# A change to a kernel

A Trainium2 kernel in raw Bass. Each change is traced through the code before it is run; then its result is given, and at the end why.

## The inputs

From the reference program:

~~~python
D_MODEL = 1024
BATCH = 1
SEQ = 512
DEPTH = 2
N_A_LAYERS = DEPTH // 2
N_B_LAYERS = DEPTH - N_A_LAYERS
EPS = 1e-6
CHUNK = 128
A_WIDTH = 2 * D_MODEL
A_GROUP_WIDTH = 256
A_GROUPS = A_WIDTH // A_GROUP_WIDTH
HEAD_DIM = 128
DILATED_GROUPS = ((128, 1), (512, 4), (2048, 16))
N_GROUPS = len(DILATED_GROUPS)
Q_HEADS_PER_GROUP = D_MODEL // HEAD_DIM
KV_HEADS_PER_GROUP = 2
Q_PER_KV = Q_HEADS_PER_GROUP // KV_HEADS_PER_GROUP
N_Q_HEADS = N_GROUPS * Q_HEADS_PER_GROUP
N_KV_HEADS = N_GROUPS * KV_HEADS_PER_GROUP
B_WIDTH = Q_HEADS_PER_GROUP * HEAD_DIM
BAND = 128
DEPTH_2 = 1
HEAD_DIM_2 = 64
FOX_HEADS = 8
DIFF_HEADS = 4
FOX_WIDTH = FOX_HEADS * HEAD_DIM_2
DIFF_WIDTH = DIFF_HEADS * 2 * HEAD_DIM_2
MIX_WIDTH = FOX_WIDTH + DIFF_WIDTH
IN_WIDTH = 3 * FOX_WIDTH + FOX_HEADS + 3 * DIFF_WIDTH
D_FF = ((8 * D_MODEL // 3 + 255) // 256) * 256
BLOCK_Q = 128
_drawn_inputs = setup_inputs
def setup_inputs(seed=0):
    out = dict(first_inputs(seed))
    for name, value in second_inputs(seed + 1).items():
        if name != "x":
            out[name + "_2"] = value
    return out
def setup_inputs(seed=0):
    import zlib
    import numpy as np
    out = dict(_drawn_inputs(seed))
    spreads = {}
    factors = {'a_ada_b': 8.0,
     'a_norm_g': 4.894,
     'a_sgu_g': 8.0,
     'a_b_spatial': 8.0,
     'kv_ada_b': 8.0,
     'kv_norm_g': 8.0,
     'k_norm_g': 8.0,
     'b_ada_b': 8.0,
     'b_norm_g': 8.0,
     'b_q_norm_g': 8.0,
     'ln1_g_2': 42.424,
     'ln2_g_2': 42.761,
     'b_f_2': 192.487,
     'fox_qk_g_2': 59.235,
     'diff_qk_g_2': 64.0,
     'diff_lam_2': 3.196,
     'diff_norm_g_2': 200.0}
    for name, (base, spread) in spreads.items():
        noise = np.random.default_rng([zlib.crc32(name.encode()), seed]).standard_normal(out[name].shape)
        drawn = base * np.exp(spread * noise) if base else spread * noise
        out[name] = __import__('jax').numpy.asarray(drawn.astype(out[name].dtype))
    for name, factor in factors.items():
        out[name] = (out[name] * factor).astype(out[name].dtype)
    return out
~~~

## The kernel

This version passes the check below. Parts that the changes do not touch are left out, as marked.

~~~python
import math
import numpy as np
import concourse.bass as bass
from concourse import mybir
from concourse.alu_op_type import AluOpType as ALU
F32 = mybir.dt.float32
F32R = mybir.dt.float32r
ACT = mybir.ActivationFunctionType
AX = mybir.AxisListType.X
P = 128
TOK = 512
TB = TOK // P
# ... lines 13 to 23 left out
FF1, FF2 = 16, 6
# ... lines 25 to 37 left out
W_DN2 = W_GU2 + FF2
W_END = W_DN2 + 4
# ... lines 40 to 78 left out
def program(nc, d):
# ... lines 80 to 90 left out
    KB = 1024
# ... lines 92 to 95 left out
    w_raw = [at(f"w_raw{s}", [P, 2048], take(8 * KB)) for s in range(2)]
# ... lines 97 to 109 left out
    w_hi = [at(f"w_hi{s}", [P, 2048], off_whi[s], F32R) for s in range(2)]
    w_lo = [at(f"w_lo{s}", [P, 2048], off_wlo[s], F32R) for s in range(2)]
# ... lines 112 to 228 left out
    def sem(name):
        return nc.alloc_semaphore(name)
# ... lines 231 to 233 left out
    w_loaded = [sem("w_loaded0"), sem("w_loaded1")]
# ... lines 235 to 242 left out
    hi_done, lo_done, lo_half_done = sem("hi_done"), sem("lo_done"), sem("lo_half_done")
    mm_done, acc_freed, v_gelu_done = sem("mm_done"), sem("acc_freed"), sem("v_gelu_done")
    gains_ready, ws_ready = sem("gains_ready"), sem("ws_ready")
    lam_part, lam_exp, lam_ready = sem("lam_part"), sem("lam_exp"), sem("lam_ready")
    sq_ready, sq_added, qsq_ready = sem("sq_ready"), sem("sq_added"), sem("qsq_ready")
    qlo_ready, half_zeroed, half_ready = sem("qlo_ready"), sem("half_zeroed"), sem("half_ready")
    sum_done, ln_done, y0_done, half_done = sem("sum_done"), sem("ln_done"), sem("y0_done"), sem("half_done")
    newton_done, rstd_done = sem("newton_done"), sem("rstd_done")
    gs_done, hx_done, hhi_done, hlo_done = sem("gs_done"), sem("hx_done"), sem("hhi_done"), sem("hlo_done")
    hx_start = sem("hx_start")
    xghi_done, xglo_done, shift_ready = sem("xghi_done"), sem("xglo_done"), sem("shift_ready")
    bias_done, bias_ready, pre_normed = sem("bias_done"), sem("bias_ready"), sem("pre_normed")
    v_sums_done, v_stat_dve, v_stat_act = sem("v_sums_done"), sem("v_stat_dve"), sem("v_stat_act")
    v_staged, mix_done, mix_freed = sem("v_staged"), sem("mix_done"), sem("mix_freed")
    gelu_done, tanh_done, uz_done = sem("gelu_done"), sem("tanh_done"), sem("uz_done")
    y_done, yhi_done, ylo_done = sem("y_done"), sem("yhi_done"), sem("ylo_done")
    qk_done, s_freed, max_done, exp_done = sem("qk_done"), sem("s_freed"), sem("max_done"), sem("exp_done")
    apart_done, spread_done, joint_step, far_ready, far_exp = sem("apart_done"), sem("spread_done"), sem("joint_step"), sem("far_ready"), sem("far_exp")
    p_ready, turn_done, v_placed = sem("p_ready"), sem("turn_done"), sem("v_placed")
    pt_act, pv_done = sem("pt_act"), sem("pv_done")
    z_exp, z_freed, z_part = sem("z_exp"), sem("z_freed"), sem("z_part")
    head_out, ybhi_done, yblo_done = sem("head_out"), sem("ybhi_done"), sem("yblo_done")
    wf_zeroed, wfhi_done, wflo_done, fg_done = sem("wf_zeroed"), sem("wfhi_done"), sem("wflo_done"), sem("fg_done")
    fgate_act, fgate_dve, c_masked_done, dist_scaled = sem("fgate_act"), sem("fgate_dve"), sem("c_masked_done"), sem("dist_scaled")
    cum_stored, c_row_loaded = sem("cum_stored"), sem("c_row_loaded")
# ... lines 268 to 273 stand in the diff
    def norm2(t, mi):
        return N_2 + 4 * t + max(0, t - 1) + mi
    def norm_d(a):
        return N_2 + (8, 13, 18, 19)[a]
    UNITS2 = [(kind, qb) for qb in range(TB) for kind in (2, 0, 1)]
    def ge(eng, semaphore, value):
        if not isinstance(value, int) or value > 0:
            eng.wait_ge(semaphore, value)
    V_CHUNKS = (*range(2, 8), *range(W_KV + 1, W_B, 2), *(W_Q2 + 3 * t + 2 for t in range(4)))
    def weights_at(u, par):
        if isinstance(u, int) and 2 * u + par in V_CHUNKS:
            return wv_hi[par], wv_lo[par]
        return w_hi[par], w_lo[par]
    def next_chunk(u, par):
        return (u, 1) if par == 0 else (u + 1, 0)
    def dilated(tile):
        return tile.rearrange("p (i r) -> p r i", r=4)
    def four(tile):
        return tile.rearrange("p (r i) -> p r i", r=4)
    def natural(tile, b):
        return four(tile)[:, :, 32 * b:32 * b + 32]
    TURNS = [[(0, P), (1, 0), (1, P), (2, 0)], [(2, P), (3, 0), (3, P)]]
    TURNS += [[(c, lo) for c in pair for lo in (2 * P, 3 * P)] for pair in ((0, 1), (2, 3))]
    def s_reads(u):
        before = sum(2 if kind == 2 else 1 for kind, qb in UNITS2[:u])
        return before, before % 2
    block = nc.Block()
    with block:
        @block.sync
        def _(sp):
            weights, ada_weights = d["weights"], d["ada"]
            def load(u, par, used=2048):
                src = weights[bass.ds(2 * u + par, 1), :, 0:used].rearrange("a p n -> p (a n)")
                sp.lower_ap_dma(src)
                ge(sp, lo_done, 2 * u + par - 3)
                sp.dma_start(w_raw[par][:, 0:used], src).then_inc(w_loaded[par], 16)
            def ada_row(k):
                src = ada_weights[bass.ds(k, 1), :, :].rearrange("a p n -> p (a n)")
                sp.lower_ap_dma(src)
                return src
            def ada_v_loads(u, par):
                for e in range(UNITS_V):
                    k = 2 * UNITS_V * u + UNITS_V * par + e
                    src = ada_row(k)
                    if isinstance(u, int) and k < UNITS_V:
                        sp.wait_ge(up_done, 12)
                    else:
                        sp.wait_ge(ada_done, k - 3)
                    sp.dma_start(ada_v[e][:, :], src).then_inc(ada_v_loaded[e], 16)
            def ada_loads(u, par):
                for e in range(UNITS_UZ):
                    k = 2 * UNITS_UZ * u + UNITS_UZ * par + e + FIRST_UZ_UNIT
                    src = ada_row(k)
                    if not (isinstance(u, int) and k < FIRST_UZ_UNIT + 2):
                        sp.wait_ge(ada_done, k - 1)
                    sp.dma_start(ada_raw[e][:, :], src).then_inc(ada_loaded[e], 16)
            def ada_out_loads(u, par):
                for e in range(UNITS_OUT):
                    k = 2 * UNITS_OUT * u + UNITS_OUT * par + e + FIRST_OUT_UNIT
                    src = ada_row(k)
                    if isinstance(u, int) and par == 0:
                        sp.wait_ge(ada_done, FIRST_OUT_UNIT - 1 + min(e, 1))
                        if e == 2:
                            sp.wait_ge(mix_done, AT)
                    else:
                        sp.wait_ge(ada_done, k - 3)
                    sp.dma_start(ada_out[e][:, :], src).then_inc(ada_out_loaded[e], 16)
            def ada_up_load(kt):
                if kt >= UP:
                    sp.wait_ge(up_done, 2 * (kt - UP) + 2)
                sp.dma_start(ada_up[kt % UP][:, :, :].rearrange("p e k -> p (e k)"), d["ada_first"][kt]).then_inc(ada_up_loaded[kt % UP], 16)
            sp.dma_start(c_in[:, :], d["c"]).then_inc(c_loaded, 16)
            for half in range(2):
                sp.dma_start(x[:, 4 * half:4 * half + 4, :], d["x"][:, 4 * half:4 * half + 4, :]).then_inc(x_loaded[half], 16)
            sp.dma_start(vecs[:, :], d["vecs"]).then_inc(vecs_loaded, 16)
            def first_load(half):
                for par in range(2):
                    part = slice(1024 * half, 1024 * half + 1024)
                    sp.dma_start(w_first[par][:, 4 * half:4 * half + 4, :].rearrange("p k n -> p (k n)"), weights[par][:, part])\
# ... lines 353 to 360 left out
            for par in range(2):
                load(1, par)
            ada_v_loads(0, 0)
            sp.dma_start(csil[1][:, :], d["c_2"][0].partition_broadcast(P)).then_inc(c2_loaded, 16)
            sp.dma_start(consts[:, :], d["tiles"]).then_inc(consts_loaded, 16)
            sp.dma_start(ws_t[:, :, :], d["spatial"]).then_inc(ws_loaded, 16)
            sp.dma_start(lam_rows[:, :], d["diff_lam_2"][0].rearrange("a b -> (a b)").partition_broadcast(P)).then_inc(small_loaded, 16)
            sp.dma_start(bf_col[:, :], d["b_f_2"].rearrange("a h -> h a")).then_inc(small_loaded, 16)
            sp.dma_start(wf_raw[:, :, :], d["forget"]).then_inc(small_loaded, 16)
            sp.dma_start(b_sp[:, :, :], d["a_b_spatial"][0].rearrange("g t -> (g t)").partition_broadcast(P)
                         .rearrange("p (g t) -> p g t", g=GROUPS)).then_inc(small_loaded, 16)
            load(2, 0)
            ada_v_loads(0, 1)
            load(2, 1)
            ada_v_loads(1, 0)
            ada_v_loads(1, 1)
            with sp.Fori(3, W_UZ // 2 + 1) as u:
                for par in range(2):
                    load(u, par)
                    ada_v_loads(u - 1, par)
            for par in range(2):
                load(W_UZ // 2 + 1, par)
                ada_loads(0, par)
            with sp.Fori(W_UZ // 2 + 2, W_OUTA // 2 + 1) as u:
                for par in range(2):
                    load(u, par)
                    ada_loads(u - W_UZ // 2 - 1, par)
            for par in range(2):
                load(W_OUTA // 2 + 1, par)
                ada_out_loads(0, par)
            with sp.Fori(W_OUTA // 2 + 2, W_KV // 2 + 1) as u:
                for par in range(2):
                    load(u, par)
                    ada_out_loads(u - W_OUTA // 2 - 1, par)
            for w in range(W_KV + 2, W_KV + 6):
                load(*divmod(w, 2))
            sp.wait_ge(acc_freed, 2 * W_KV - 12)
            for r in range(4):
                for b in range(4):
                    sp.dma_start(v_b[32 * r:32 * r + 32, b, 0:256], v_turn[32 * b:32 * b + 32, r, :]).then_inc(v_placed, 16)
            with sp.Fori(W_KV // 2 + 3, W_Q2 // 2) as u:
                for par in range(2):
                    load(u, par)
            with sp.Fori(W_Q2 // 2, W_DN2 // 2) as u:
# ... lines 405 to 411 stand in the diff
            sp.wait_ge(stored, 16 * KT)
        @block.gpsimd
        def _(pool):
            def stage(j, par):
                ge(pool, mix_done, j - 1)
                nc.gpsimd.tensor_tensor(v_stage[par][:, :, :], v[:, :, bass.ds(j * P, P)],
                                        v_stat[:, 5, :].unsqueeze(2).broadcast_to([P, TB, P]), ALU.mult).then_inc(v_staged, 1)
            def sum_squares(k, total, tile):
                for m in range(1, KT - 1):
                    pool.wait_ge(sq_ready, 8 * k + m + 1)
                    if m > 1:
                        pool.wait_ge(sq_added, 6 * k + m - 1)
                    nc.gpsimd.tensor_tensor(total, tile(0) if m == 1 else total, tile(m), ALU.add).then_inc(sq_added, 1)
            nc.gpsimd.memset(one_row[:, :], 1.0).then_inc(one_ready, 1)
            nc.gpsimd.memset(idle[:, :].bitcast(F32), 0.0).then_inc(idle_ready, 1)
            nc.gpsimd.memset(half_r[:, :].bitcast(F32), 0.0).then_inc(half_zeroed, 1)
            nc.gpsimd.memset(eps_tile[:, :], EPS)
            nc.gpsimd.memset(ones_r[:, :].bitcast(F32), 1.0).then_inc(ones_ready, 1)
            pool.wait_ge(half_zeroed, 1)
            pool.wait_ge(ones_ready, 1)
            for e in range(2):
                if e:
                    pool.wait_ge(half_ready, 1)
                part = slice(64 * e, 64 * e + 64)
                nc.gpsimd.memset(half_r[part, part].bitcast(F32), 1.0).then_inc(half_ready, 1)
            pool.wait_ge(half_ready, 2)
            pool.wait_ge(v_stat_dve, 3)
            stage(0, 0)
            stage(1, 1)
            with pool.Fori(1, AT // 2) as i:
                for par in range(2):
                    stage(2 * i + par, par)
            sum_squares(1, sq_sum[:, :], lambda m: sq_a[m % 2][:, :])
            def quarters(m):
                pool.wait_ge(exp_done, 4 * m + 4)
                ge(pool, spread_done, m)
                stats = row_stat[:, 0, :, :].rearrange("p k n -> p (k n)").unsqueeze(1).broadcast_to([P, 4, 16])
                nc.gpsimd.tensor_tensor(row_apart[:, :, :], stats, own_quarter.unsqueeze(2).broadcast_to([P, 4, 16]), ALU.mult).then_inc(apart_done, 1)
            pool.wait_ge(blocks_loaded, 16)
            for m in range(QH):
                quarters(m)
            pool.wait_ge(pv_done, 4 * QH)
            nc.gpsimd.memset(wf_hi[:, :, :].bitcast(F32), 0.0).then_inc(wf_zeroed, 1)
# ... lines 455 to 460 stand in the diff
            def to_hi(u, par, used=2048):
                act.wait_ge(w_loaded[par], 16 * u)
                if not (isinstance(u, int) and 2 * u + par == 2):
                    act.wait_ge(mm_done, 4 * u + 2 * par - 2)
                nc.scalar.activation(weights_at(u, par)[0][:, 0:used], w_raw[par][:, 0:used], ACT.Copy).then_inc(hi_done, 1)
            def rstd_start(k, total, count, whole=False):
                act.wait_ge(sum_done, k + 1)
                ge(act, rstd_done if whole else newton_done, k)
                nc.scalar.activation(y0[:, :], total, ACT.Ln, scale=1.0 / count, bias=eps_col).then_inc(ln_done, 1)
                act.wait_ge(ln_done, k + 1)
                nc.scalar.activation(y0[:, :], y0[:, :], ACT.Exp, scale=-0.5).then_inc(y0_done, 1)
                act.wait_ge(y0_done, k + 1)
                if not whole:
                    act.wait_ge(rstd_done, k)
                nc.scalar.activation(y0_half[:, :], y0[:, :], ACT.Square, scale=math.sqrt(0.5 / count)).then_inc(half_done, 1)
            def square(src, hi, full, bias=0.0):
                nc.scalar.activation(hi[:, :], src[:, :], ACT.Square, bias=bias)
                nc.scalar.activation(full[:, :], src[:, :], ACT.Square, bias=bias).then_inc(qsq_ready, 1)
            def h_round(e, shift, dilate, kts=range(KT), h=h_hi):
                for kt in kts:
                    act.wait_ge(hx_done, 8 * e + kt + 1)
                    src, dst = hx[kt % 2][:, :], h[:, kt, :]
                    nc.scalar.activation(four(dst) if dilate else dst, dilated(src) if dilate else src, ACT.Identity,
                                         bias=mods[:, shift + kt:shift + kt + 1]).then_inc(hhi_done, 1)
            def x_round(i, m, dilate=False):
                act.wait_ge(gs_done, (1, 3, 4)[i])
                if dilate:
                    nc.scalar.activation(four(h_hi[:, m, :]), dilated(x[:, m, :]), ACT.Identity, scale=gscale[:, m:m + 1]).then_inc(xghi_done, 1)
                else:
                    nc.scalar.activation(xg_hi[:, m, :], x[:, m, :], ACT.Identity, scale=gscale[:, m:m + 1]).then_inc(xghi_done, 1)
# ... lines 491 to 503 left out
            for kt in range(KT):
                if kt == KT - 1:
                    to_hi(1, 0)
# ... lines 507 to 509 left out
                nc.scalar.activation(h_full[:, kt, :], x_n[:, kt, :], ACT.Identity, bias=shift, scale=gain).then_inc(hx_done, 1)
                act.wait_ge(hx_done, kt + 1)
                nc.scalar.activation(h_hi[:, kt, :], h_full[:, kt, :], ACT.Copy).then_inc(hhi_done, 1)
# ... lines 513 to 531 left out
            to_hi(1, 1)
# ... lines 533 to 535 left out
            to_hi(2, 0)
            v_chunk(1, 0)
            v_chunk(1, 1)
            for u in range(2, W_UZ // 2):
                for par in range(2):
                    to_hi(*next_chunk(u, par))
# ... lines 542 to 544 left out
            nc.scalar.activation(v_stat[:, 1, :], v_stat[:, 0, :], ACT.Ln, scale=1.0 / AW, bias=eps_col).then_inc(v_stat_act, 1)
            act.wait_ge(v_stat_act, 1)
            nc.scalar.activation(v_stat[:, 2, :], v_stat[:, 1, :], ACT.Exp, scale=-0.5).then_inc(v_stat_act, 1)
            act.wait_ge(v_stat_act, 2)
            nc.scalar.activation(v_stat[:, 3, :], v_stat[:, 2, :], ACT.Square, scale=math.sqrt(0.5 / AW)).then_inc(v_stat_act, 1)
            act.wait_ge(lam_part, 2)
            nc.scalar.activation(lam_two[:, :], lam_two[:, :], ACT.Exp).then_inc(lam_exp, 1)
            def uz_pair(u):
                j = 2 * u - W_UZ
                for par in range(2):
                    to_hi(*next_chunk(u, par))
# ... lines 556 to 560 left out
                    nc.scalar.activation(tanh_z[:, :], G[2 * par + 1][:, :], ACT.Tanh, scale=0.5).then_inc(tanh_done, 1)
                    act.wait_ge(y_done, j + par + 1)
                    nc.scalar.activation(y_hi[:, j + par, :], mixed[par][:, :], ACT.Copy).then_inc(yhi_done, 1)
# ... lines 564 to 569 left out
            for m in range(KT):
                to_hi(*divmod(W_OUTA + m + 1, 2))
                if m == KT - 1:
                    to_hi(W_KV // 2, 1)
# ... lines 574 to 577 left out
            to_hi(W_KV // 2 + 1, 0)
# ... lines 579 to 582 left out
            to_hi(W_KV // 2 + 1, 1)
            rstd_start(N_K, NB[:, :], P, True)
            rstd_start(N_K + 1, NB[:, :], P)
            for c in range(1, NKV // 2):
                u = W_KV // 2 + c
                for par in range(2):
                    tiles = (4 * c + 2 * par - 4, 4 * c + 2 * par - 3)
                    if (c, par) != (1, 0):
                        to_hi(*next_chunk(u, par))
# ... lines 592 to 602 left out
            def head(n, p, mho, attend, project):
# ... lines 604 to 607 left out
                def z_start():
                    act.wait_ge(mm_done, 2 * w0)
                    act.wait_ge(acc_freed, 2 * w0 - 17)
                    nc.scalar.activation(z_t[:, :], G[1][:, :], ACT.Exp, scale=-1.0).then_inc(z_exp, 1)
                    if not (isinstance(n, int) and n < 3):
                        act.wait_ge(head_out, n - 2)
                    nc.scalar.activation(z_b[1 - p][:, :], G[1][:, :], ACT.Copy).then_inc(z_freed, 1)
# ... lines 615 to 624 left out
                def turn_copy(m, c):
# ... lines 626 to 628 left out
                    nc.scalar.activation(p_t[c % 2][:, 0:width], (T0, T1)[c % 2][:, 0:width], ACT.Copy).then_inc(pt_act, 1)
# ... lines 630 to 640 left out
                if project:
                    to_hi(u0, 1)
                else:
                    to_hi(*divmod(W_OUTB + 1, 2))
# ... lines 645 to 654 left out
                if project:
                    squares(1)
                    rstd_start(k + 1, NB[:, :], P)
                    to_hi(u0 + 1, 0)
# ... lines 659 to 664 left out
            def out_round(n, p, mho):
                act.wait_ge(head_out, n - 1)
                nc.scalar.activation(yb_hi[:, mho + 4 * p, :], yb[:, :], ACT.Copy).then_inc(ybhi_done, 1)
# ... lines 668 to 676 left out
            for c in range(4):
                if c < 3:
                    to_hi(*divmod(W_OUTB + c + 2, 2))
                else:
                    act.wait_ge(wf_zeroed, 2)
                    act.wait_ge(small_loaded, 64)
                    nc.scalar.activation(wf_hi[:, :, 0:8], wf_raw[:, :, :], ACT.Copy).then_inc(wfhi_done, 1)
                for m in (2 * c, 2 * c + 1):
                    if m == KT - 1:
                        to_hi(*divmod(W_Q2 + 1, 2))
# ... lines 687 to 701 left out
            nc.scalar.activation(gate_exp[:, :], gate_abs[:, :], ACT.Exp, scale=-1.0).then_inc(fgate_act, 1)
            to_hi(*divmod(W_Q2 + 2, 2))
# ... lines 704 to 709 left out
            def turn2_copy(n):
                act.wait_ge(turn2_done, n + 1)
                width = (UNITS2[n % 12][1] + 1) * P
                nc.scalar.activation(pt_2[n % 3][:, 0:width], T0[:, 0:width], ACT.Copy).then_inc(pt2_done, 1)
            def fox_round(a):
                act.wait_ge(pv2_done, 12 * a + 12)
                nc.scalar.activation(m_hi[:, a, :], AD[:, :], ACT.Copy).then_inc(mhi_done, 1)
# ... lines 717 to 721 left out
            def diff_round(a):
                act.wait_ge(rstd_done, norm_d(a) + 1)
                nc.scalar.activation(m_hi[:, 4 + a, :], d_out[:, :], ACT.Copy).then_inc(mhi_done, 1)
# ... lines 725 to 734 left out
            to_hi(*divmod(W_Q2 + 3, 2))
# ... lines 736 to 738 left out
            for t in range(1, 5):
# ... lines 740 to 742 left out
                for u in range(12):
# ... lines 744 to 746 left out
                    if project and u == 8:
                        to_hi(*divmod(w0 + 3, 2))
# ... lines 749 to 752 left out
                    for e in range(sets):
                        ex = nc.scalar.activation(s_2[n % 3][:, e, 0:width], s_2[n % 3][:, e, 0:width], ACT.Exp, scale=-1.0,
# ... lines 755 to 762 left out
                    if t == 4 and u == 5:
                        to_hi(*divmod(W_OUT2 + 1, 2))
                    if project and u == 1:
                        to_hi(*divmod(w0 + 1, 2))
# ... lines 767 to 775 left out
                    if project and u == 4:
                        to_hi(*divmod(w0 + 2, 2))
# ... lines 778 to 783 left out
            for c in range(4):
                if c < 3:
                    to_hi(*divmod(W_OUT2 + c + 2, 2))
                for m in (2 * c, 2 * c + 1):
                    if m == KT - 1:
                        to_hi(W_GU1 // 2, 1)
# ... lines 790 to 793 left out
            to_hi(W_GU1 // 2 + 1, 0)
            def gate_up(u, f, par, first):
                shifted = isinstance(u, int) and par == 0
                if shifted:
                    act.wait_ge(pre_normed, 4)
                    nc.scalar.activation(tanh_g[0][:, :], pre[0][:, :], ACT.Tanh).then_inc(tanhg_done, 1)
                else:
                    if not isinstance(u, int):
                        to_hi(*next_chunk(u, par))
                    act.wait_ge(mm_done, 4 * u + 2 * par + 1)
                    ge(act, gulo_done, f + first - 1)
                    nc.scalar.activation(tanh_g[par][:, :], G[2 * par][:, :], ACT.Tanh, scale=0.5).then_inc(tanhg_done, 1)
                if shifted:
                    act.wait_ge(pre_normed, 6)
                else:
                    act.wait_ge(acc_freed, 4 * u + 2 * par - 14)
                nc.scalar.activation(gu_hi[:, f, :], gu[par][:, :], ACT.Copy).then_inc(guhi_done, 1)
            for par in range(2):
                gate_up(W_GU1 // 2, par, par, 0)
            with act.Fori(W_GU1 // 2 + 1, W_DN1 // 2) as u:
                for par in range(2):
                    gate_up(u, 2 * (u - W_GU1 // 2) + par, par, 0)
            with act.Fori(W_DN1 // 2, W_GU2 // 2) as u:
                for par in range(2):
                    to_hi(*next_chunk(u, par))
# ... lines 819 to 826 stand in the diff
                return tile.bitcast(F32)
            def stt(out, in0, scalar, in1, op0, op1, **more):
                return nc.vector.scalar_tensor_tensor(out, in0, scalar, in1, op0, op1, **more)
            def to_lo(u, par, used=2048):
                dve.wait_ge(hi_done, 2 * u + par - 1)
                ge(dve, lo_done, 2 * u + par - 2)
                hi, lo = weights_at(u, par)
                nc.vector.tensor_tensor(lo[:, 0:used], w_raw[par][:, 0:used], f32(hi[:, 0:used]), ALU.subtract).then_inc(lo_done, 1)
            def to_lo_half(u, par, half):
                dve.wait_ge(hi_done, 2 * u + par - 1)
                dve.wait_ge(lo_done, 2 * u + par - 2)
                part = slice(1024 * half, 1024 * half + 1024)
                return nc.vector.tensor_tensor(w_lo[par][:, part], w_raw[par][:, part], f32(w_hi[par][:, part]), ALU.subtract)
            def unit(k, tile, cond):
                stt(tile[:, :], tile[:, :], 1.0, csil[cond][:, :], ALU.mult, ALU.mult,
                    accum_out=mods[:, bass.ds(k + FIRST_MODS, 1)]).then_inc(ada_done, 1)
            def ada_v_units(u, par):
                for e in range(UNITS_V):
                    dve.wait_ge(ada_v_loaded[e], 16 * (2 * u + par + 1))
                    unit(2 * UNITS_V * u + UNITS_V * par + e, ada_v[e], 0)
            def ada_units(j, cond):
                for e in range(UNITS_UZ):
# ... lines 849 to 854 left out
            def add_bias(lo, hi):
                dve.wait_ge(ada_done, hi - FIRST_MODS)
                nc.vector.tensor_tensor(mods[:, lo:hi], mods[:, lo:hi], mod_bias[:, lo:hi], ALU.add).then_inc(mods_ready, 1)
            def gain(e, scale, g, have):
                dve.wait_ge(mods_ready, have)
                dve.wait_ge(hx_done, 8 * e)
                stt(gscale[:, :], mods[:, scale:scale + 8], 1.0, vecs[:, g:g + 8], ALU.add, ALU.mult).then_inc(gs_done, 1)
                dve.wait_ge(gs_done, e)
            def rstd_end(k, total, count, rstd=rstd):
                dve.wait_ge(half_done, k + 1)
                stt(y0_half[:, :], total, count * EPS, y0_half[:, :], ALU.add, ALU.mult).then_inc(newton_done, 1)
# ... lines 866 to 874 left out
            def newton(k, count):
                dve.wait_ge(half_done, k + 1)
                stt(y0_half[:, :], NB[:, :], count * EPS, y0_half[:, :], ALU.add, ALU.mult).then_inc(newton_done, 1)
# ... lines 878 to 880 left out
            def shifted(out, acc, shift, gain, seen):
                nc.vector.tensor_scalar(out, acc, shift, gain, ALU.add, ALU.mult).then_inc(pre_normed, 1)
# ... lines 883 to 886 left out
            def x_norm(k, e, first):
# ... lines 888 to 891 left out
                stt(y0_half[:, :], NB[:, :], DM * EPS, y0_half[:, :], ALU.add, ALU.mult).then_inc(newton_done, 1)
# ... lines 893 to 897 left out
            def h_rest(e, kt, shift, dilate, h=(h_hi, h_lo)):
# ... lines 899 to 902 left out
                stt(lo, src, mods[:, shift + kt:shift + kt + 1], hi, ALU.add, ALU.subtract).then_inc(hlo_done, 1)
# ... lines 904 to 923 left out
            def shift_sum(i, n):
                dve.wait_ge(bias_done, i + 1)
                sums = AD[:, 0:2 * n].rearrange("p (h e) -> p h e", e=2)
                nc.vector.tensor_reduce(w_shift[:, 0:n], sums, AX, ALU.add).then_inc(bias_ready, 1)
# ... lines 928 to 933 left out
            def update_x(m, acc, gate, mm, n, dilate=False):
                dve.wait_ge(mm_done, mm)
                xm = dilated(x[:, m, :]) if dilate else x[:, m, :]
                stt(xm, four(acc) if dilate else acc, mods[:, bass.ds(m + gate, 1)], xm, ALU.mult, ALU.add).then_inc(acc_freed, n)
            def up_unit(kt):
# ... lines 939 to 944 left out
                nc.vector.tensor_tensor(mods[:, pair], mods[:, pair], mod_bias[:, pair], ALU.add).then_inc(up_out, 1)
                dve.wait_ge(up_out, kt + 1)
                stt(gscale[:, kt:kt + 1], mods[:, SCALE_A + 2 * kt:SCALE_A + 2 * kt + 1], 1.0, vecs[:, G_A + kt:G_A + kt + 1],
                    ALU.add, ALU.mult).then_inc(gsa_done, 1)
            for i in range(KT // 2):
                dve.wait_ge(sq_ready, 2 * i + 2)
                nc.vector.tensor_tensor(sq_first[2 * i][:, :], sq_first[2 * i][:, :], sq_first[2 * i + 1][:, :], ALU.add)\
# ... lines 952 to 966 left out
            to_lo(1, 0)
# ... lines 968 to 971 left out
            to_lo(1, 1)
# ... lines 973 to 981 left out
            to_lo(2, 0)
            ada_v_units(1, 0)
            ada_v_units(1, 1)
            for u in range(2, W_UZ // 2):
                for par in range(2):
                    to_lo(*next_chunk(u, par))
                    ada_v_units(u, par)
            dve.wait_ge(v_sums_done, 2 * GROUPS)
            nc.vector.tensor_reduce(v_stat[:, 0, :], v_sums[:, :, :], AX, ALU.add).then_inc(v_stat_dve, 1)
            dve.wait_ge(v_stat_act, 3)
            dve.wait_ge(v_stat_dve, 1)
            stt(v_stat[:, 4, :], v_stat[:, 0, :], AW * EPS, v_stat[:, 3, :], ALU.add, ALU.mult).then_inc(v_stat_dve, 1)
# ... lines 994 to 996 left out
            stt(neg_lam[:, :], lam_two[:, 1:2], -LAM_INIT, lam_two[:, 0:1], ALU.add, ALU.subtract).then_inc(lam_ready, 1)
            def uz_pair(u, cond):
                jj = 2 * u - W_UZ
                g = u - W_UZ // 2
                for par in range(2):
                    j = jj + par
                    to_lo(*next_chunk(u, par))
# ... lines 1004 to 1006 left out
                    stt(tanh_z[:, :], tanh_z[:, :], 1.0, G[2 * par + 1][:, :], ALU.add, ALU.mult).then_inc(acc_freed, 2)
# ... lines 1008 to 1011 left out
                    stt(mix, (T0, T1)[par][:, :].rearrange("p (c t) -> p c t", c=TB), vecs[:, bass.ds(j + G_SGU, 1)],
                        b_sp[:, bass.ds(g, 1), :].broadcast_to([P, TB, P]), ALU.mult, ALU.add).then_inc(mix_freed, 1)
# ... lines 1014 to 1031 left out
            for m in range(KT):
                u, par = divmod(W_OUTA + m, 2)
                ada_out_units(m, (0, 1))
                to_lo(*next_chunk(u, par))
# ... lines 1036 to 1039 left out
            to_lo(W_KV // 2, 1)
# ... lines 1041 to 1048 left out
            to_lo(W_KV // 2 + 1, 0)
# ... lines 1050 to 1059 left out
            for par in range(2):
                if par == 1:
                    to_lo(W_KV // 2 + 1, 1)
# ... lines 1063 to 1065 left out
            for c in range(1, NKV // 2):
                u = W_KV // 2 + c
                for par in range(2):
                    tiles = (4 * c + 2 * par - 4, 4 * c + 2 * par - 3)
                    if (c, par) != (1, 0):
                        to_lo(*next_chunk(u, par))
# ... lines 1072 to 1099 left out
            def head(n, p, mh, mho, attend, project):
# ... lines 1101 to 1107 left out
                def z_bound():
                    dve.wait_ge(z_exp, n)
                    nc.vector.tensor_scalar(z_t[:, :], z_t[:, :], FAR, 1.0, ALU.min, ALU.add).then_inc(z_part, 1)
# ... lines 1111 to 1118 left out
                def logits(c):
# ... lines 1120 to 1126 left out
                    stt(s_b[c][:, lo:256], bias_blocks[:, lo:256], slope(0), bank[:, lo:256], ALU.mult, ALU.add)
                    for g in (1, 2):
                        s = slice(P * (g + 1), P * (g + 2))
                        last = stt(s_b[c][:, s], bias_blocks[:, s], slope(g), bank[:, s], ALU.mult, ALU.add)
# ... lines 1131 to 1140 left out
                def joint_max():
# ... lines 1142 to 1146 left out
                    for side in range(2):
                        nc.vector.tensor_reduce(row_stat[:, 1, :, 4 * side:4 * side + 4].rearrange("p k e -> p e k"), spread_by[:, 1 - side], AX, ALU.add).then_inc(joint_step, 1)
# ... lines 1149 to 1153 left out
                def joint_weight():
# ... lines 1155 to 1157 left out
                    nc.vector.tensor_tensor(row_sum[:, :], row_far[:, 0, :], row_far[:, 1, :], ALU.add).then_inc(joint_step, 1)
# ... lines 1159 to 1189 left out
                if first:
                    to_lo(u0, 1)
                if attend:
                    joint_max()
                if project:
                    if not first:
                        to_lo(u0, 1)
# ... lines 1197 to 1224 left out
                if project:
                    if not attend:
                        to_lo(u0 + 1, 0)
# ... lines 1228 to 1230 left out
                    if attend:
                        to_lo(u0 + 1, 0)
                else:
                    z_divide(1, 2)
                    z_gate(2)
                    to_lo(*divmod(W_OUTB + 1, 2))
# ... lines 1237 to 1249 left out
            for c in range(4):
# ... lines 1251 to 1258 left out
                if c < 3:
                    to_lo(*divmod(w + 2, 2))
            x_rest(1, KT - 2)
            to_lo(*divmod(W_Q2 + 1, 2))
# ... lines 1263 to 1270 left out
            nc.vector.tensor_scalar(gate_min[:, :], T0[0:8, :], bf_col[:, :], 0.0, ALU.add, ALU.min).then_inc(fgate_dve, 1)
# ... lines 1272 to 1274 left out
            to_lo(*divmod(W_Q2 + 2, 2))
# ... lines 1276 to 1283 left out
            nc.vector.tensor_tensor_scan(cum[:, :], gate_one[:, :], gate_log[:, :], 0.0, ALU.mult, ALU.add).then_inc(fgate_dve, 1)
# ... lines 1285 to 1297 left out
            def least(out, score, bias, start, value):
                return nc.vector.tensor_tensor_reduce(out, score, bias, -1.0, start, ALU.add, ALU.min, value)
            def mask_rows(a):
                mask = consts[:, K_MASK:K_MASK + P].unsqueeze(1).broadcast_to([P, TB, P])
                for kind in range(2):
                    nc.vector.tensor_tensor(c_masked[2 * a + kind][:, :].rearrange("p (b k) -> p b k", b=TB),
                                            c_row[2 * a + kind].rearrange("p (b k) -> p b k", b=TB), mask, ALU.add)\
                        .then_inc(c_masked_done, 1)
            def logits2(n):
                a, u = divmod(n, 12)
# ... lines 1308 to 1330 left out
            def weights2(n):
                a, u = divmod(n, 12)
# ... lines 1333 to 1342 left out
                else:
# ... lines 1344 to 1346 left out
                    stt(p1, s_2[n % 3][:, 1, 0:width], lam_inv[:, 0:1], p1, ALU.mult, ALU.add).then_inc(p2_ready, 1)
# ... lines 1348 to 1357 left out
            to_lo(*divmod(W_Q2 + 3, 2))
# ... lines 1359 to 1365 left out
            for t in range(1, 5):
# ... lines 1367 to 1369 left out
                for u in range(13):
# ... lines 1371 to 1388 left out
                    if project and u in (2, 12):
                        to_lo(*divmod(w0 + (1 if u == 2 else 3), 2))
# ... lines 1391 to 1402 left out
                    if project and u == 6:
                        to_lo(*divmod(w0 + 2, 2))
# ... lines 1405 to 1408 left out
            to_lo_half(*divmod(W_OUT2 + 1, 2), 0).then_inc(lo_half_done, 1)
            weights2(47)
            to_lo_half(*divmod(W_OUT2 + 1, 2), 1).then_inc(lo_done, 1)
# ... lines 1412 to 1418 left out
            for c in range(4):
# ... lines 1420 to 1424 left out
                if c < 3:
                    to_lo(*divmod(w + 2, 2))
                    x_rest(2, 2 * c)
            x_rest(2, KT - 2)
            to_lo(W_GU1 // 2, 1)
# ... lines 1430 to 1432 left out
            def gate_up_first():
# ... lines 1434 to 1436 left out
                to_lo(W_GU1 // 2 + 1, 0)
                dve.wait_ge(bias_ready, 3)
                dve.wait_ge(acc_freed, 2 * W_GU1 - 14)
                nc.vector.tensor_scalar(pre[0][:, :], pre[0][:, :], w_shift[:, 0:1], 0.5, ALU.add, ALU.mult).then_inc(pre_normed, 1)
                dve.wait_ge(pre_normed, 4)
                dve.wait_ge(tanhg_done, 1)
                stt(tanh_g[0][:, :], tanh_g[0][:, :], 1.0, pre[0][:, :], ALU.add, ALU.mult).then_inc(pre_normed, 1)
                dve.wait_ge(pre_normed, 5)
                stt(gu[0][:, :], pre[1][:, :], w_shift[:, 1:2], tanh_g[0][:, :], ALU.add, ALU.mult).then_inc(pre_normed, 1)
                dve.wait_ge(guhi_done, 1)
                nc.vector.tensor_tensor(gu_lo[:, 0, :], gu[0][:, :], f32(gu_hi[:, 0, :]), ALU.subtract).then_inc(gulo_done, 1)
            def gate_up(u, f, par, first):
                if not isinstance(u, int):
                    to_lo(*next_chunk(u, par))
                dve.wait_ge(tanhg_done, f + first + 1)
                stt(tanh_g[par][:, :], tanh_g[par][:, :], 1.0, G[2 * par][:, :], ALU.add, ALU.mult).then_inc(acc_freed, 1)
                dve.wait_ge(mm_done, 4 * u + 2 * par + 2)
                dve.wait_ge(acc_freed, 4 * u + 2 * par - 15)
                stt(gu[par][:, :], tanh_g[par][:, :], 0.5, G[2 * par + 1][:, :], ALU.mult, ALU.mult).then_inc(acc_freed, 1)
                dve.wait_ge(guhi_done, f + first + 1)
                nc.vector.tensor_tensor(gu_lo[:, f, :], gu[par][:, :], f32(gu_hi[:, f, :]), ALU.subtract).then_inc(gulo_done, 1)
            gate_up_first()
            gate_up(W_GU1 // 2, 1, 1, 0)
            with dve.Fori(W_GU1 // 2 + 1, W_DN1 // 2) as u:
                for par in range(2):
                    gate_up(u, 2 * (u - W_GU1 // 2) + par, par, 0)
            with dve.Fori(W_DN1 // 2, W_GU2 // 2) as u:
                for par in range(2):
                    to_lo(*next_chunk(u, par))
                    update_x(2 * (u - W_DN1 // 2) + par, G[2 * par][:, :], GATE_2, 4 * u + 2 * par + 2, 2)
            with dve.Fori(W_GU2 // 2, W_DN2 // 2) as u:
                for par in range(2):
# ... lines 1469 to 1476 stand in the diff
        def _(pe):
            def mm(out, lhsT, rhs, start, stop):
                return nc.tensor.matmul(out, lhsT, rhs, start=start, stop=stop)
            def split(out, parts, n, pieces):
                for kt in pieces:
                    a_hi, a_lo, b_hi, b_lo = parts(kt)
                    mm(out, a_hi, b_hi, kt == 0, False)
                    mm(out, a_hi, b_lo, False, False)
                    last = mm(out, a_lo, b_hi, False, kt == n - 1)
                return last
            def columns(out, par, half, kts, hi, lo_kt, pieces=None):
                n = 256 if kts <= KT else P
                wh = w_hi[par][:, 0:kts * n].rearrange("p (k n) -> p k n", k=kts)
                wl = w_lo[par][:, 0:kts * n].rearrange("p (k n) -> p k n", k=kts)
                for kt in pieces or range(kts):
                    a_hi, a_lo = wh[:, kt, P * half:P * half + P], wl[:, kt, P * half:P * half + P]
                    mm(out, a_hi, hi[:, kt, :], kt == 0, False)
                    mm(out, a_hi, lo_kt(kt), False, False)
                    last = mm(out, a_lo, hi[:, kt, :], False, kt == kts - 1)
                return last
            def h_lo_of(kt):
                return h_lo[:, kt, :]
# ... lines 1499 to 1503 left out
            def chunk_ready(u, par):
                pe.wait_ge(lo_done, 2 * u + par - 1)
# ... lines 1506 to 1515 left out
            def shift_bias(i, par, halves, kts):
                pe.wait_ge(shift_ready, 2 * i + 2)
                wh = w_hi[par][:, :].rearrange("p (k n) -> p k n", k=KT)
                wl = w_lo[par][:, :].rearrange("p (k n) -> p k n", k=KT)
# ... lines 1520 to 1526 left out
            def raw_chunk(i, w, halves, hi, lo_kt, freed, k, norm, sq=sq):
                chunk_ready(*divmod(w, 2))
# ... lines 1529 to 1555 left out
            def v_pair(u, first=False):
                for par in range(2):
                    chunk_ready(u, par)
# ... lines 1559 to 1590 left out
            def uz_pair(u):
                jj = 2 * u - W_UZ
                for par in range(2):
                    j = jj + par
                    chunk_ready(u, par)
# ... lines 1596 to 1610 left out
            def out_a(u, first=False):
                for par in range(2):
                    m = 2 * u - W_OUTA + par
                    chunk_ready(u, par)
# ... lines 1615 to 1632 left out
            for c in range(NKV // 2):
# ... lines 1634 to 1636 left out
                else:
                    chunk_ready(w // 2, 0)
# ... lines 1639 to 1649 left out
                if c == 0:
                    chunk_ready(w // 2, 1)
# ... lines 1652 to 1660 left out
                chunk_ready(w // 2, 1)
# ... lines 1662 to 1668 left out
            def head(n, p, attend, project, prior):
# ... lines 1670 to 1673 left out
                def piece(mi):
                    if mi % 2 == 0:
                        chunk_ready(u0, mi // 2)
# ... lines 1677 to 1765 left out
            def values(m, q, c):
# ... lines 1767 to 1769 left out
                for n, (tile, lo) in enumerate(TURNS[c]):
                    weights = p_t[c % 2][:, P * n:P * n + P]
                    if c < 2:
                        last = mm(natural(AD[:, :], tile), v_b[:, tile - 1 + lo // P, P * q:P * q + P], weights, (c, n) == (0, 0), False)
                    else:
                        g = lo // P - 1
                        last = mm(AD[:, P * tile:P * tile + P], v_b[:, tile, P * (2 * g + q):P * (2 * g + q + 1)], weights, False, (c, n) == (3, 3))
# ... lines 1777 to 1779 left out
            def early_output(half, kts, heads):
                chunk_ready(*divmod(W_OUTB, 2))
# ... lines 1782 to 1797 left out
            def output(w0, hi, lo_kt, lo_made, rest, early, between=None):
                late = tuple(kt for kt in range(KT) if kt not in early)
                for c, kts in ((1, early), *((0, (kt,)) for kt in rest), (1, late), (2, range(KT)), (3, range(KT))):
# ... lines 1801 to 1803 left out
                    else:
                        chunk_ready(*divmod(w, 2))
                    if c == 0:
                        pe.wait_ge(lo_made, KT - len(rest) + rest.index(kts[0]) + 1)
                    for half in range(2):
                        if c >= 2:
                            pe.wait_ge(acc_freed, 2 * w + half - 19)
                        if between and c == 1 and kts is early and half == 0:
                            columns(G[2 * (w % 2) + half][:, :], w % 2, half, KT, hi, lo_kt, kts[:2])
                            between()
                            chunk_ready(*divmod(w, 2))
# ... lines 1815 to 1833 left out
            def scores2(n):
                a, u = divmod(n, 12)
# ... lines 1836 to 1853 left out
            def values2(n):
                a, u = divmod(n, 12)
# ... lines 1856 to 1950 left out
            def gate_up(u):
                for par in range(2):
                    chunk_ready(u, par)
# ... lines 1954 to 1959 left out
            chunk_ready(W_GU1 // 2, 1)
            for half in range(2):
                pe.wait_ge(acc_freed, 2 * W_GU1 + half - 17)
            for kt in range(KT):
                h_ready(4, kt)
                for half in range(2):
                    last = columns(G[2 + half][:, :], 1, half, KT, h_hi, h_lo_of, (kt,))
                    if kt == KT - 1:
                        last.then_inc(mm_done, 1)
            with pe.Fori(W_GU1 // 2 + 1, W_DN1 // 2) as u:
                gate_up(u)
            def down(u, first=False):
                for par in range(2):
                    chunk_ready(u, par)
                    pe.wait_ge(acc_freed, 4 * u + 2 * par - 18)
                    for piece in (range(FF1 - 2), range(FF1 - 2, FF1)):
                        if first and par == 0:
                            pe.wait_ge(gulo_done, piece[-1] + 1)
                        last = columns(G[2 * par][:, :], par, 0, FF1, gu_hi, gu_lo_of, piece)
                    last.then_inc(mm_done, 2)
            down(W_DN1 // 2, True)
            with pe.Fori(W_DN1 // 2 + 1, W_GU2 // 2) as u:
                down(u)
# ... lines 1983 to 1989 stand in the diff
                    if w == W_DN2:
                        pe.wait_ge(gulo_done, FF1 + piece[-1] + 1)
                    for half in range(2):
                        last = columns(G[2 * (w % 2) + half][:, :], w % 2, half, FF2, gu_hi, gu_lo_of, piece)
                        if piece[-1] == FF2 - 1:
                            last.then_inc(mm_done, 1)
INPUTS = ["c", "c_2", "a_b_spatial", "diff_lam_2", "b_f_2"]
def layout(inputs):
    src = {name: np.asarray(a) for name, a in inputs.items()}
    def kn(w):
        return w.reshape(-1, P, w.shape[1]).transpose(1, 0, 2)
    w_in_a, w_out_a, w_kv = kn(src["a_w_in"][0]), kn(src["a_w_out"][0]), kn(src["w_kv"])
    w_in_b, w_out_b = kn(src["b_w_in"][0]), kn(src["b_w_out"][0])
    w_in_2, w_out_2 = kn(src["w_in_2"][0]), kn(src["w_out_2"][0])
    w_gate, w_up, w_down = kn(src["w_gate_2"][0]), kn(src["w_up_2"][0]), kn(src["w_down_2"][0])
    chunks = []
    def span(w, lo, n=256):
        chunks.append([w[:, :, lo:lo + n]])
    def pair(wa, a, wb, b):
        chunks.append([wa[:, :, a:a + P], wb[:, :, b:b + P]])
    def gate_up(first, n):
        for f in range(first, first + n):
# ... lines 2012 to 2037 left out
    gate_up(FF1, FF2)
    for c in range(4):
        span(w_down[:, FF1:], 256 * c)
    weights = np.zeros((W_END, P, 2048), np.float32)
    for w, parts in enumerate(chunks):
        tile = np.concatenate(parts, axis=2)
        weights[w, :, 0:tile.shape[1] * tile.shape[2]] = tile.reshape(P, -1)
# ... lines 2045 to 2054 left out
    arrays.update(weights=weights, ada=np.stack(ada[FIRST_MODS:]), ada_first=ada_first, vecs=np.concatenate(rows, axis=0).T, tiles=tiles, blocks=blocks,
# ... lines 2056 to 2068 left out
~~~

## The check

Each version is built for the chip and then run in the instruction-level simulator with its race detector on. The run must end, and the outputs must be finite and agree with the reference within bounds. A version can fail by a data race, a semaphore race, a deadlock, NaN or inf, wrong values, a read of memory that it has not written, or a refusal by the build. The simulator fills memory that was never written with NaN and refuses most reads of bytes that still belong to an earlier tile.

## Change 1, to the kernel above

~~~diff
--- before.py
+++ after.py
@@ -268,6 +268,7 @@
     qk2_done, s2_freed, max2_part, exp2_done = sem("qk2_done"), sem("s2_freed"), sem("max2_part"), sem("exp2_done")
     inv2_done, p2_ready, turn2_done, pt2_done, pv2_done = sem("inv2_done"), sem("p2_ready"), sem("turn2_done"), sem("pt2_done"), sem("pv2_done")
     mhi_done, mlo_done, diff_freed = sem("mhi_done"), sem("mlo_done"), sem("diff_freed")
+    neg_done, rest_added = sem("neg_done"), [sem("rest_added0"), sem("rest_added1")]
     tanhg_done, gz_done, guhi_done, gulo_done = sem("tanhg_done"), sem("gz_done"), sem("guhi_done"), sem("gulo_done")
     N_X0, N_X1, N_K, N_Q, N_X2, N_2 = 0, 1, 2, 8, 32, 33
     N_X3 = N_2 + 20
@@ -405,7 +406,10 @@
                 for par in range(2):
                     load(u, par)
             for w in range(W_DN2, W_END):
-                load(*divmod(w, 2), FF2 * 256)
+                if w < W_END - 1:
+                    load(*divmod(w, 2), FF2 * 256)
+            sp.wait_ge(rest_added[1], 16)
+            sp.dma_start(w_raw[1][:, 0:FF2 * 256], weights[W_END - 1][:, 0:FF2 * 256]).then_inc(w_loaded[1], 16)
             for m in range(KT):
                 sp.wait_ge(acc_freed, 2 * W_DN2 - 15 + m)
                 sp.dma_start(d["out"][:, m, :], x[:, m, :]).then_inc(stored, 16)
@@ -455,6 +459,10 @@
             nc.gpsimd.memset(wf_lo[:, :, :].bitcast(F32), 0.0).then_inc(wf_zeroed, 1)
             sum_squares(2, sq_sum[:, :], lambda m: sq[m % 2][:, :])
             sum_squares(3, sq_sum[:, :], lambda m: sq[m % 2][:, :])
+            used = FF2 * 256
+            for w in range(W_DN2 + 1, W_END):
+                pool.wait_ge(neg_done, w - W_DN2)
+                pool.dma_start(w_lo[w % 2][:, 0:used].bitcast(F32), w_raw[w % 2][:, 0:used], accum_op=ALU.add).then_inc(rest_added[w % 2], 16)
         @block.scalar
         def _(act):
             eps_col = eps_tile[:, :]
@@ -819,8 +827,11 @@
             with act.Fori(W_GU2 // 2, W_DN2 // 2) as u:
                 for par in range(2):
                     gate_up(u, 2 * (u - W_GU2 // 2) + par, par, FF1)
+            used = FF2 * 256
             for w in range(W_DN2 + 1, W_END):
-                to_hi(*divmod(w, 2), FF2 * 256)
+                to_hi(*divmod(w, 2), used)
+                act.wait_ge(hi_done, w - 1)
+                nc.scalar.activation(w_lo[w % 2][:, 0:used], w_hi[w % 2][:, 0:used].bitcast(F32), ACT.Copy, scale=-1.0).then_inc(neg_done, 1)
         @block.vector
         def _(dve):
             def f32(tile):
@@ -1469,8 +1480,6 @@
                     gate_up(u, 2 * (u - W_GU2 // 2) + par, par, FF1)
             for c in range(4):
                 w = W_DN2 + c
-                if c < 3:
-                    to_lo(*divmod(w + 1, 2), FF2 * 256)
                 for half in range(2):
                     update_x(2 * c + half, G[2 * (w % 2) + half][:, :], GATE_2, 2 * w + half + 1, 1)
         @block.tensor
@@ -1983,7 +1992,10 @@
             with pe.Fori(W_GU2 // 2, W_DN2 // 2) as u:
                 gate_up(u)
             for w in range(W_DN2, W_END):
-                chunk_ready(*divmod(w, 2))
+                if w == W_DN2:
+                    chunk_ready(*divmod(w, 2))
+                else:
+                    pe.wait_ge(rest_added[w % 2], 32 if w == W_END - 1 else 16)
                 for half in range(2):
                     pe.wait_ge(acc_freed, 2 * w + half - 19)
                 for piece in (range(FF2 - 2), range(FF2 - 2, FF2)) if w == W_DN2 else (range(FF2),):
~~~

### Trace

1. The diff, hunk by hunk, with D = `W_DN2` (even, since chunks pair by `W_DN2 // 2`) and `W_END` = D+4.
 - Semaphores `neg_done`, `rest_added[0]` and `rest_added[1]` are added.
 - Sync: chunks D to D+2 still use `load`. Chunk D+3 is loaded into `w_raw[1][:, 0:1536]` after `rest_added[1]` ≥ 16 and raises `w_loaded[1]`.
 - Pool: for D+1, D+2 and D+3 an accumulating DMA adds `w_raw[w % 2]` into `w_lo[w % 2]`, 1536 fp32 per partition.
 - Scalar: after each `to_hi`, a Copy with scale -1 writes `w_lo` from `w_hi`.
 - Vector: three `to_lo` calls go.
 - Tensor: `chunk_ready` for D+1 to D+3 becomes a wait on `rest_added`.

2. Counts of the old counters. `to_lo` for chunk w waits `lo_done` ≥ w-2, so that counter is w-1 after it. `hi_done` is likewise w-1 after `to_hi(w)`. `update_x` waits `2 * w + half + 1`, so `mm_done` is 2w+2 after chunk w. The last `gate_up` trip, par 1, makes chunk D through `next_chunk`, leaving `lo_done` at D-1 for good. Does any wait ask for more? `load(D)` asks D-3, `load(D+1)` D-2, `load(D+2)` D-1. The old D+3 load would have asked D, and it is replaced. `chunk_ready(D)` asks D-1. Later `chunk_ready` calls are replaced. No printed wait on `lo_done` is orphaned.

3. Chunk D+1, buffers of parity 1. `load` overwrites `w_raw[1]` after `lo_done` ≥ D-2, meaning chunk D-1's subtraction has read it. That subtraction itself waited for `to_hi(D-1)`. `to_hi(D+1)` waits `w_loaded[1]` ≥ 16·(D/2) and `mm_done` ≥ 2(D+1)-2 = 2D, the value after chunk D-1. The matmuls of D-1 have therefore finished with both `w_hi[1]` and `w_lo[1]`. The new Copy comes after this wait on the same engine, so its overwrite of `w_lo[1]` is ordered too. The earlier Vector write of `w_lo[1]` is ordered through the matmuls that waited on `lo_done`.

4. Does the Copy read a `w_hi[1]` that is still being written? The Trainium skill's Vector engine page warns that a same-engine read after write, ScalarE included, can be stale without a semaphore. The diff puts `act.wait_ge(hi_done, w - 1)` between them. For w = D+1 this is D, exactly the count raised by `to_hi(D+1)`. For D+2 and D+3 it is D+1 and D+2, again exact. The read is ordered.

5. Pool's DMA for D+1 waits `neg_done` ≥ 1, raised on completion of the Copy. It reads and rewrites `w_lo[1]`, both complete through that wait. It also reads `w_raw[1]`, whose load Scalar had waited for before `to_hi`. No other DMA touches `w_lo[1]` then. The second and third waits are 2 and 3, and the Copies raise exactly three. The issue runs to the end of Pool's block after `sum_squares(3, ...)`. Those sums wait on `sq_ready` from the earlier norm, and nothing there depends on D+1.

6. Who orders the reload of `w_raw[1]` for D+3? Sync waits `rest_added[1]` ≥ 16. The first DMA on that counter gives 16 when all its data has landed, so its source read is over. The `to_hi(D+1)` read precedes `neg_done`, hence also precedes that DMA. With the Vector subtraction gone there is no third reader. The load goes through.

7. Chunk D+2, parity 0. `load(D+2)` waits `lo_done` ≥ D-1, so chunk D's last `w_raw[0]` reader is done. `to_hi(D+2)` asks `mm_done` ≥ 2D+2, the value after chunk D's matmuls. Hence `w_hi[0]` and `w_lo[0]` are free for `to_hi` and the Copy. The DMA raises `rest_added[0]` to 16, and PE waits 16.

8. Chunk D+3. The load raises `w_loaded[1]` to 16·(D/2+1), which is what `to_hi` asks as 16·u. It continues the same sequence of one increment per odd chunk. `mm_done` ≥ 2D+4 means chunk D+1's matmuls have ended, so `w_lo[1]` may be negated again. The DMA takes `rest_added[1]` from 16 to 32, and PE asks 32 at `W_END - 1`.

9. Can a wait for 16 on `rest_added[1]` be met by mixed increments? The D+3 DMA needs `neg_done` 3, and that needs `mm_done` 2D+4. So PE must have passed its D+1 wait. Sync's wait of 16 also precedes the load that feeds D+3. Two DMAs are never in flight on that counter. DMAs D+1 and D+2 may overlap, but their semaphores and buffers differ. The same argument covers `w_loaded[1]`: the D+3 load starts only after Scalar consumed D+1's.

10. Does PE still see a complete `w_hi`? It formerly relied on `lo_done`. Now the chain is `to_hi` → `hi_done` wait → Copy → `neg_done` → DMA → `rest_added`. Every link is a completion increment. Chunk D+1 still has `pe.wait_ge(acc_freed, 2 * w + half - 19)`, and chunk D keeps its `gulo_done` wait. PE's program order carries the latter to the later chunks.

11. Is there a cycle? D+1: load, hi, neg, add, matmul, with inputs only from D-1 and D. D+2 needs chunk D's matmul. D+3 needs the D+1 add and the D+1 matmul. `update_x` on Vector waits only on `mm_done`, and its `acc_freed` increments no longer stand behind `to_lo`. Sync's output stores come after the D+3 load, which does not depend on any store. No cycle.

12. Values: the Copy stores -hi; hi is already float32r, so negation loses nothing. The addition gives raw - hi in fp32, the same difference as the old `to_lo`, but stored unrounded through `.bitcast(F32)`. hi carries the leading bits, so the rest is small, and any narrowing when the PE reads it as float32r affects only the tail of a small term. Width: `FF2 * 256` = 1536, and `columns` with kts = 6 reads 6·256 = 1536 columns. All bytes are covered.

13. Legality: the Trainium skill's DMA page gives accumulation to SWDGE only, and this DMA is issued from Pool. It makes a float32r destination a cast; here both sides are fp32 through the bitcast. SBUF to SBUF, 128 partitions, contiguous rows of 6 KiB, each destination element named once. The page's warning about another access to accumulated bytes is met by steps 3, 5 and 8. Does writing a matmul operand through an fp32 view trip the build? `half_r` and `wf_hi` are written with `.bitcast(F32)` by Pool; that is a memset and not a DMA, so a check aimed at DMA producers cannot be excluded from the printed lines. ScalarE computes `scale * in`, so a constant scale on Copy has a place in the formula. The semaphores printed are below the 256 on the core, of which some are reserved.

14. Placement: the offsets of `w_lo` and `w_raw` rest on left-out lines. The added code allocates no SBUF tile, and no fault can be drawn from them.

15. Weighing: no printed ordering gap, count error or cycle was found. The riskiest new access is the accumulate into `w_lo[1]` for D+3, closed by `mm_done` ≥ 2D+4 inside `to_hi` and by `pool.wait_ge(neg_done, w - W_DN2)`. The remaining doubt is a builder rule on the fp32 view or the DMA accumulate. The forecast is a pass.

Verdict before the run: it passes the check (chance of passing: 83 in 100).

### Result

The version passed the check. It also gave the right result on a Trainium2 chip.

## Why change 1 passed

A near version failed with a semaphore race:

~~~text
SemaphoreRace: Pool (I-829) increments semaphore 230:rest_added from 16 to 32 and is not ordered after SP (I-684)'s wait for it >= 16, which can be met by Pool (I-827) (incremented it to 16) and also by this update: on hardware the wait may pass after either.
~~~

From that version to this one:

~~~diff
--- before.py
+++ after.py
@@ -269,5 +269,5 @@
     inv2_done, p2_ready, turn2_done, pt2_done, pv2_done = sem("inv2_done"), sem("p2_ready"), sem("turn2_done"), sem("pt2_done"), sem("pv2_done")
     mhi_done, mlo_done, diff_freed = sem("mhi_done"), sem("mlo_done"), sem("diff_freed")
-    neg_done, rest_added = sem("neg_done"), sem("rest_added")
+    neg_done, rest_added = sem("neg_done"), [sem("rest_added0"), sem("rest_added1")]
     tanhg_done, gz_done, guhi_done, gulo_done = sem("tanhg_done"), sem("gz_done"), sem("guhi_done"), sem("gulo_done")
     N_X0, N_X1, N_K, N_Q, N_X2, N_2 = 0, 1, 2, 8, 32, 33
@@ -407,7 +407,8 @@
                     load(u, par)
             for w in range(W_DN2, W_END):
-                if w == W_END - 1:
-                    sp.wait_ge(rest_added, 16)
-                load(*divmod(w, 2), FF2 * 256)
+                if w < W_END - 1:
+                    load(*divmod(w, 2), FF2 * 256)
+            sp.wait_ge(rest_added[1], 16)
+            sp.dma_start(w_raw[1][:, 0:FF2 * 256], weights[W_END - 1][:, 0:FF2 * 256]).then_inc(w_loaded[1], 16)
             for m in range(KT):
                 sp.wait_ge(acc_freed, 2 * W_DN2 - 15 + m)
@@ -462,5 +463,5 @@
             for w in range(W_DN2 + 1, W_END):
                 pool.wait_ge(neg_done, w - W_DN2)
-                pool.dma_start(w_lo[w % 2][:, 0:used].bitcast(F32), w_raw[w % 2][:, 0:used], accum_op=ALU.add).then_inc(rest_added, 16)
+                pool.dma_start(w_lo[w % 2][:, 0:used].bitcast(F32), w_raw[w % 2][:, 0:used], accum_op=ALU.add).then_inc(rest_added[w % 2], 16)
         @block.scalar
         def _(act):
@@ -1995,5 +1996,5 @@
                     chunk_ready(*divmod(w, 2))
                 else:
-                    pe.wait_ge(rest_added, 16 * (w - W_DN2))
+                    pe.wait_ge(rest_added[w % 2], 32 if w == W_END - 1 else 16)
                 for half in range(2):
                     pe.wait_ge(acc_freed, 2 * w + half - 19)
~~~

The easiest place to break was the reuse of `w_raw[1]`. The load of the last chunk, `W_END - 1`, must not overwrite it until the accumulating DMA for `W_DN2 + 1` has read it. `sp.wait_ge(rest_added[1], 16)` holds this, because the only earlier increment of that counter is that DMA's.

The near version had one `rest_added`. Pool's second DMA, for `W_DN2 + 2`, waits only for `neg_done` 2, behind which stands `mm_done` ≥ 2·`W_DN2` + 2. Nothing makes it follow SP's wait, or the first DMA's increment that this wait counts. The message says that I-829 takes the counter from 16 to 32 and is not ordered after I-684's wait, first met by I-827. The DMA page says two DMAs in flight on one semaphore can fill each other's count, so SP could have reloaded a buffer still being read. The rule comes from the message and that page.

With counters by parity, the next increment of `rest_added[1]` belongs to the last chunk. Its DMA follows SP's own load, through `w_loaded[1]`, `to_hi`, and `neg_done` 3. PE's wait for 16 is also over by then, since that `to_hi` needs `mm_done` 2·`W_DN2` + 4.

The direct `dma_start` also avoids `load`'s wait for `lo_done` ≥ `W_DN2`; the counter now ends at `W_DN2 - 1`. That stall in the near version was not reported, since the race ended the run first.

The trace in hindsight. The forecast was right. Step 9 decided it: it asked whether mixed increments could meet the wait for 16, noted that the DMAs for D+1 and D+2 may overlap, and closed it by their separate semaphores. Steps 2 and 8 settle the counts: `lo_done` ends at D-1, and the last `to_hi` asks `mm_done` 2D+4. The result settles step 13's doubt about a build refusal of the fp32 view or the accumulating DMA, step 12's precision, and step 14's unseen placement, which rested on left-out lines.

To carry over. When several DMAs signal one consumer chain and a buffer is reloaded on a partial count, check that the next DMA on that semaphore is ordered after the wait, or after the increments that the wait counts. If it is ordered after neither, give each in-flight buffer its own semaphore. When increments of an old counter are removed, recount every wait on it, those inside helpers such as `load` included.
